# A change to a kernel

A Trainium2 kernel in raw Bass. Each change is traced through the code before it is run; then its result is given, and at the end why.

## The inputs

From the reference program:

~~~python
D_MODEL = 1024
BATCH = 1
SEQ = 2048
DEPTH = 1
GRID_W = 64
HEAD_DIM = 64
N_Q_HEADS = 8
N_KV_HEADS = 2
Q_PER_KV = N_Q_HEADS // N_KV_HEADS
ATTN_WIDTH = N_Q_HEADS * HEAD_DIM
KV_WIDTH = N_KV_HEADS * HEAD_DIM
N_FOURIER_GROUPS = 4
FOURIER_GROUP_DIM = 128
FOURIER_WIDTH = N_FOURIER_GROUPS * FOURIER_GROUP_DIM
IN_WIDTH = ATTN_WIDTH + 2 * KV_WIDTH + FOURIER_WIDTH + 2 * D_MODEL
ROPE_THETA = 10000.0
ROPE_PAIRS_PER_AXIS = HEAD_DIM // 4
Q_BLOCK = 128
D_FF = 2816
CONV_WIDTH = 3
NORM_EPS = 1e-6
kernel_name = "hybrid_gqa_fnet_convffn_block"
_drawn_inputs = setup_inputs
def setup_inputs(seed: int = 0) -> dict:
    key = jax.random.key(seed)
    ks = jax.random.split(key, 19)
    L = DEPTH
    def nrm(k, shape, scale):
        return jax.random.normal(k, shape, jnp.float32) * scale
    return {
        "x": nrm(ks[0], (BATCH, SEQ, D_MODEL), 1.0),
        "c": nrm(ks[1], (BATCH, D_MODEL), 1.0),
        "w_ada": nrm(ks[2], (L, D_MODEL, 6 * D_MODEL), 0.5 * D_MODEL ** -0.5),
        "b_ada": nrm(ks[3], (L, 6 * D_MODEL), 0.01),
        "mix_pre_g": 1.0 + nrm(ks[4], (L, D_MODEL), 0.02),
        "w_in": nrm(ks[5], (L, D_MODEL, IN_WIDTH), D_MODEL ** -0.5),
        "q_norm_g": 1.0 + nrm(ks[6], (L, HEAD_DIM), 0.02),
        "k_norm_g": 1.0 + nrm(ks[7], (L, HEAD_DIM), 0.02),
        "b_gate": nrm(ks[8], (L, 2 * D_MODEL), 0.01),
        "w_attn_branch": nrm(ks[9], (L, ATTN_WIDTH, D_MODEL), ATTN_WIDTH ** -0.5),
        "w_fourier_branch": nrm(ks[10], (L, FOURIER_WIDTH, D_MODEL), FOURIER_WIDTH ** -0.5),
        "w_out": nrm(ks[11], (L, D_MODEL, D_MODEL), D_MODEL ** -0.5),
        "mix_post_g": 1.0 + nrm(ks[12], (L, D_MODEL), 0.02),
        "ffn_pre_g": 1.0 + nrm(ks[13], (L, D_MODEL), 0.02),
        "w_up": nrm(ks[14], (L, D_MODEL, 2 * D_FF), D_MODEL ** -0.5),
        "conv_w": nrm(ks[15], (L, CONV_WIDTH, 2 * D_FF), CONV_WIDTH ** -0.5),
        "conv_b": nrm(ks[16], (L, 2 * D_FF), 0.01),
        "w_down": nrm(ks[17], (L, D_FF, D_MODEL), D_FF ** -0.5),
        "ffn_post_g": 1.0 + nrm(ks[18], (L, D_MODEL), 0.02),
    }
def setup_inputs(seed=0):
    import zlib
    import numpy as np
    out = dict(_drawn_inputs(seed))
    spreads = {}
    factors = {'b_ada': 3.787,
     'mix_pre_g': 8.0,
     'q_norm_g': 8.0,
     'k_norm_g': 8.0,
     'b_gate': 38.752,
     'mix_post_g': 8.0,
     'ffn_pre_g': 19.392,
     'conv_b': 40.302,
     'ffn_post_g': 33.136}
    for name, (base, spread) in spreads.items():
        noise = np.random.default_rng([zlib.crc32(name.encode()), seed]).standard_normal(out[name].shape)
        drawn = base * np.exp(spread * noise) if base else spread * noise
        out[name] = __import__('jax').numpy.asarray(drawn.astype(out[name].dtype))
    for name, factor in factors.items():
        out[name] = (out[name] * factor).astype(out[name].dtype)
    return out
~~~

## The kernel

This version passes the check below. Parts that the changes do not touch are left out, as marked.

~~~python
import math
from contextlib import ExitStack
import numpy as np
import concourse.bass as bass
from concourse import mybir
F32 = mybir.dt.float32
F32R = mybir.dt.float32r
ALU = mybir.AluOpType
ACT = mybir.ActivationFunctionType
AX = mybir.AxisListType
P = 128
D = 1024
S = 2048
KD = D // P
NT = S // P
BLK = 512
NB = S // BLK
HD = 64
NH = 8
NQC = NH * HD // P
NKV = 2
NG = 4
FW = NG * P
DFF = 2816
NP = DFF // P
# ... lines 26 to 31 left out
class Res:
# ... lines 33 to 46 left out
    def ps(self, name, shape, dt=F32):
        return self.ctx.enter_context(self.nc.psum_tensor(f"{self.tag}_{name}", shape, dt))
    def sem(self, name):
        handle = self.ctx.enter_context(self.nc.semaphore(f"{self.tag}_{name}"))
        self.sem_nums.append(handle.num)
        return handle
# ... lines 53 to 56 left out
def product3(pe, out, w_hi, w_lo, x_hi, x_lo, first, last):
    pe.matmul(out, w_hi, x_hi, start=first, stop=False)
    pe.matmul(out, w_hi, x_lo, start=False, stop=False)
    return pe.matmul(out, w_lo, x_hi, start=False, stop=last)
def load_constants(nc, ident_d, ident, ones):
    with Res(nc, "const") as r:
        loaded = r.sem("loaded")
        with r.block() as block:
            @block.sync
            def _(sp):
# ... lines 67 to 69 left out
            def _(dve):
# ... lines 71 to 80 left out
        self.bias = r.sb("ada_bias", [P, 6 * KD])
        self.gains = r.sb("ada_gains", [P, 2, KD])
# ... lines 83 to 88 left out
        self.s_small, self.s_row, self.s_out = r.sem("ada_small"), r.sem("ada_rows_loaded"), r.sem("ada_stored")
# ... lines 90 to 94 left out
    def load(self, sp, i, first=0, last=KD):
# ... lines 96 to 103 left out
        before = self.gates.index(part)
# ... lines 105 to 158 left out
def norm_phase(nc, tag, x_d, nblocks, ident, scale, shift, hT_hi, hT_lo, make_ada=None, c_d=None, c_act=None):
    TB = BLK // P
    RING = 4
    ON_DVE = (1, 4, 7)
    with Res(nc, tag) as r:
# ... lines 164 to 167 left out
        ps = r.ps("ps", [P, RING, BLK])
        s_x = [[r.sem(f"x{i}_{j}") for j in range(TB)] for i in range(2)]
# ... lines 170 to 185 left out
        with r.block() as block:
            @block.sync
            def _(sp):
# ... lines 189 to 205 left out
            def _(act):
                def root(b):
                    u = b % 2
                    for j in range(TB):
# ... lines 210 to 212 left out
                        act.activation(junk[:], x[u][:, j, :], ACT.Square, accum_out=sums[u][:, j:j + 1]).then_inc(s_sq, 1)
# ... lines 214 to 219 left out
                for b in range(nblocks):
# ... lines 221 to 224 left out
                    for n in range(b * KD, (b + 1) * KD):
# ... lines 226 to 229 left out
                        act.activation(full[:, n % RING, :], ps[:, n % RING, :], ACT.Identity,
                                       bias=shift[:, k:k + 1], scale=scale[:, k:k + 1]).then_inc(s_full, 1)
            @block.vector
            def _(dve):
# ... lines 234 to 261 left out
            def _(pool):
# ... lines 263 to 266 left out
            def _(pe):
# ... lines 268 to 280 left out
def f_phase(nc, w_f, hT_hi, hT_lo, f_d, make_ada):
    with Res(nc, "fin") as r:
        WS = 4
        w_st = r.sb("w_st", [P, WS, FW])
        w_hi = r.sb("w_hi", [P, KD, FW], F32R)
        w_lo = r.sb("w_lo", [P, KD, FW], F32R)
        out = r.sb("out", [P, 4, FW])
        ps = r.ps("ps", [P, 4, FW])
        s_w = [r.sem(f"w{i}") for i in range(WS)]
        s_hi, s_lo, s_mm, s_ev = (r.sem(n) for n in ("hi", "lo", "mm", "ev"))
        s_out = [r.sem(f"out{i}") for i in range(4)]
        ada = make_ada(r)
        ADA_AT = [3, 6, 9, 13]
        with r.block() as block:
            @block.sync
            def _(sp):
# ... lines 297 to 306 left out
                sp.wait_ge(ada.s_out, 32)
                for i in range(4):
                    sp.wait_ge(s_out[i], 16 * NT // 4)
            @block.vector
            def _(dve):
                for k in range(KD):
                    dve.wait_ge(s_w[k % WS], 16 * (k // WS + 1))
                    dve.tensor_copy(w_hi[:, k, :], w_st[:, k % WS, :]).then_inc(s_hi, 1)
                    dve.wait_ge(s_hi, k + 1)
                    dve.tensor_tensor(w_lo[:, k, :], w_st[:, k % WS, :], w_hi[:, k, :], ALU.subtract).then_inc(s_lo, 1)
# ... lines 317 to 320 left out
            def _(act):
                for t in range(NT):
                    act.wait_ge(s_mm, t + 1)
                    if t >= 4:
                        act.wait_ge(s_out[t % 4], 16 * (t // 4))
                    act.activation(out[:, t % 4, :], ps[:, t % 4, :], ACT.Copy).then_inc(s_ev, 1)
                    act.wait_ge(s_ev, t + 1)
                    act.dma_start(f_d[t], out[:, t % 4, :]).then_inc(s_out[t % 4], 16)
            @block.tensor
            def _(pe):
                for t in range(NT):
# ... lines 332 to 335 left out
                    for k in range(KD):
# ... lines 337 to 339 left out
                        m = product3(pe, ps[:, t % 4, :], hT_hi[:, k, cols], hT_lo[:, k, cols],
                                     w_hi[:, k, :], w_lo[:, k, :], k == 0, k == KD - 1)
                    m.then_inc(s_mm, 1)
def proj_phase(nc, w_z, hT_hi, hT_lo, b_gate, qk_g, rope_cos, rope_sin, head_mean_d, ident, f_d, qk_d, gates_d,
# ... lines 344 to 346 left out
    C1, C2, C3 = (math.cos(2 * math.pi * n / N1) for n in (1, 2, 3))
    NV = 53
# ... lines 349 to 354 stand in the diff
        w_lo = [r.sb(f"w_lo{i}", [P, KD, P], F32R) for i in range(2)]
        out = r.sb("out", [P, NB, BLK])
# ... lines 357 to 359 left out
        bg = r.sb("bg", [P, 2 * KD])
        gains = r.sb("gains", [P, NQC + 1])
# ... lines 362 to 367 left out
        q_hi = [nc.alloc_sbuf_tensor_at(f"proj_q_hi{i}", [P, S], F32R, offset=side_at + (2 + i) * S * 4) for i in range(2)]
        zg, sq, std, rot = (side[:, a, b * 2 * BLK:(b + 1) * 2 * BLK].rearrange("p (s q) -> p s q", s=2)
# ... lines 370 to 379 stand in the diff
            r.sem(n) for n in ("w_hi_made", "w_lo_made", "products", "zg_sq", "mean", "root", "rotated", "v_or_gate", "rope"))
        s_sw = [r.sem(f"pairs_swapped{i}") for i in range(2)]
# ... lines 382 to 385 left out
        s_un, s_mr, s_m2, s_mt, s_mc, s_mst = (
            r.sem(n) for n in ("max_scores", "max_read", "max_of_row", "max_turned", "max_row", "max_stored"))
# ... lines 388 to 398 stand in the diff
                def load(c, u):
                    sp.dma_start(w_st[:, u:u + 1, :, :],
                                 w_z[bass.ds(c, 1), :, :].rearrange("o p (k m) -> p o k m", k=KD)).then_inc(s_w[u], 16)
                load(0, 0)
                for dst, src in ((cos, rope_cos), (sin, rope_sin), (bg[:], b_gate), (gains[:], qk_g),
# ... lines 404 to 406 left out
                def swap_pairs(i):
                    sp.wait_ge(s_zg, i + 1)
                    for a in range(2):
                        sp.dma_start(rot[a:P:2, i % 2, :], zg[1 - a:P:2, i % 2, :]).then_inc(s_sw[i % 2], 16)
# ... lines 411 to 418 left out
                def load_q(g):
                    sp.dma_start(q_hi[g % 2][:].bitcast(F32), qk_d[0, g]).then_inc(s_q[g % 2], 16)
                def store_gate(j, n):
                    sp.wait_ge(s_out, NB * (j + 1) + n + 1)
# ... lines 423 to 429 left out
                for n in range(NB):
                    sp.wait_ge(s_st[n], 64)
                load_q(0)
                load_q(1)
                for j in range(2 * KD):
# ... lines 435 to 438 left out
                    if in_quarter == 0 and g:
                        sp.wait_ge(s_zst, 32 * g)
                        load_f(g)
                        if g + 1 < NG:
                            sp.wait_ge(s_un, NU * g)
# ... lines 444 to 455 left out
                sp.wait_ge(s_zst, 32 * NG)
# ... lines 457 to 460 left out
            def _(pool):
                for c in range(NQC + 1):
                    for n in range(NB):
                        cols = slice(n * BLK, (n + 1) * BLK)
                        pool.wait_ge(s_rhi, NB * c + n + 1)
                        pool.dma_start(qk_d[0, c, :, cols], hi_st[:, n, :].bitcast(F32)).then_inc(s_st[n], 16)
                        pool.wait_ge(s_rlo, NB * c + n + 1)
                        pool.dma_start(qk_d[1, c, :, cols], out[:, n, :]).then_inc(s_st[n], 16)
# ... lines 469 to 550 left out
                for n in range(NB):
                    pool.wait_ge(s_st[n], STORED)
            @block.scalar
            def _(act):
                def hi_part(c, i, u):
                    act.wait_ge(s_w[u], 16 * i + 16)
                    act.activation(w_hi[u][:], w_st[:, u, :, :], ACT.Copy).then_inc(s_hi, 1)
                def root(c, n):
# ... lines 559 to 561 left out
                    act.activation(std[:, n % 2, :], ps_ms[:, n % 2, :], ACT.Sqrt, bias=eps[:, 0:1]).then_inc(s_std, 1)
                def rotated_hi(i):
                    act.wait_ge(s_rot, i + 1)
                    act.activation(hi_st[:, i % NB, :], out[:, i % NB, :], ACT.Copy).then_inc(s_rhi, 1)
# ... lines 566 to 568 left out
                for c in range(NQC + 1):
                    if c:
                        act.wait_ge(s_mm, 4 * c)
                    hi_part(c + 1, (c + 1) // 2, (c + 1) % 2)
                    for n in range(NB):
# ... lines 574 to 581 stand in the diff
                            root(c, n - 1)
                    root(c, NB - 1)
                def next_hi(c):
# ... lines 585 to 587 left out
                rotated_hi(NROPE - 2)
                for n in range(NB):
                    if n == 1:
# ... lines 591 to 597 stand in the diff
                    for n in range(NB):
                        act.wait_ge(s_mm, 4 * (NQKV + j) + n + 1)
                        if j == 0:
# ... lines 601 to 607 stand in the diff
                    dve.wait_ge(s_hi, c + 1)
                    dve.tensor_tensor(w_lo[u][:], w_st[:, u, :, :], w_hi[u][:], ALU.subtract).then_inc(s_lo, 1)
                def rotated_lo(i):
# ... lines 611 to 616 left out
                for c in range(NQC + 1):
                    lo_part(c + 1, (c + 1) % 2)
                    for n in range(NB):
# ... lines 620 to 622 left out
                        zc, rc, sc = zg[:, n % 2, :], rot[:, n % 2, :], std[:, n % 2, :]
# ... lines 624 to 633 left out
                        if c:
                            dve.wait_ge(s_st[n], 32 * c)
# ... lines 636 to 638 left out
                def split_v(n):
                    src = ps_sw[:, n % 2, :].rearrange("p (t a d) -> p a t d", a=NKV, d=HD)
# ... lines 641 to 649 left out
                mx_of = mx.rearrange("p (a t q) -> p a t q", a=2, q=NB)
                def read_max(m):
                    g, i = divmod(m, NU)
                    tile, quarter = divmod(i, NB)
# ... lines 654 to 660 stand in the diff
                                          ALU.max).then_inc(s_m2, 1)
                for j in range(2 * KD):
# ... lines 663 to 669 stand in the diff
                dve.wait_ge(s_mt, 1)
# ... lines 671 to 686 stand in the diff
                    pe.wait_ge(s_zg, 4 * c + n + 1)
                    if c or n >= 2:
                        pe.wait_ge(s_rot, 4 * c + n - 1)
                    pe.matmul(ps_ms[:, n % 2, :], head_mean, sq[:, n % 2, :], start=True, stop=True).then_inc(s_ms, 1)
                for c in range(NQC + 2):
                    pe.wait_ge(s_lo, c + 1)
                    for n in range(NB):
                        if c:
                            pe.wait_ge(s_zg, 4 * (c - 1) + n + 1)
                        if c <= NQC and n >= 2:
# ... lines 697 to 703 stand in the diff
                        pe.wait_ge(s_rot, NROPE)
                    else:
                        pe.wait_ge(s_v, 4 * (n - 1))
                    for t in range(BLK // P):
                        m = pe.transpose(ps_sw[:, n % 2, t * P:(t + 1) * P], out[:, n, t * P:(t + 1) * P], ident[:])
                    m.then_inc(s_tr, 1)
                def max_scores(m):
                    g, i = divmod(m, NU)
                    tile, quarter = divmod(i, NB)
                    if i == 0:
                        pe.wait_ge(s_q[g % 2], 16 * (g // 2 + 1))
                    if m == 0:
                        pe.wait_ge(s_rot, NROPE)
# ... lines 717 to 734 stand in the diff
                pe.transpose(ps_ms[:, 0, 0:P], mx2, ident[:]).then_inc(s_mt, 1)
        return s_st
def fourier_phase(nc, heads, z_d, t_pos, t_chan, yT_d, used_sems):
    with Res(nc, "fft") as r:
# ... lines 739 to 744 left out
        yT = r.sb("yT", [P, 2, S])
        ps_g = r.ps("ps_g", [P, 2, BLK])
        ps_y = r.ps("ps_y", [P, 4, BLK])
        s_z = [[r.sem(f"z_loaded{i}_{a}") for a in range(2)] for i in range(2)]
        s_out = [r.sem(f"y_stored{i}") for i in range(2)]
        s_tp = [r.sem(f"tp_loaded{i}") for i in range(K1 // 3)]
        s_tc, s_tabs, s_g, s_ghi, s_glo, s_y, s_yev = (
            r.sem(n) for n in ("tc_loaded", "table_steps", "g", "g_hi_made", "g_lo_made", "y", "y_copied"))
        NBK = (K1 + 1) // 2
        PIECES = [(0, 3, False), (3, 3, False), (6, 3, False), (1, 4, True), (5, 3, True)]
        NY = len(PIECES)
        steps = [("G", 0, k) for k in range(K1)]
        for g in range(1, NG):
            steps += [("G", g, k) for k in range(K1)] + [("Y", g - 1, j) for j in range(NY)]
        steps += [("Y", NG - 1, j) for j in range(NY)]
        def width(b):
            return min(2, K1 - 2 * b)
        with r.block() as block:
            @block.sync
            def _(sp):
                def load_z(g):
                    if g >= 2:
                        sp.wait_ge(s_g, NBK * (g - 1))
                    for a in range(2):
                        for part, dst in enumerate((z_hi, z_lo)):
# ... lines 770 to 778 stand in the diff
                    if k == 0:
                        load_z(0)
                sp.dma_start(tc_st[:], t_chan).then_inc(s_tc, 16)
                for g in range(1, NG):
                    load_z(g)
                sp.wait_ge(heads.s_zero, heads.FIRST_ROWS)
# ... lines 785 to 792 stand in the diff
            def _(act):
                def high_part(g, b):
                    act.wait_ge(s_g, NBK * g + b + 1)
                    if g >= 2:
                        act.wait_ge(s_y, NY * (g - 1))
                    m = width(b)
                    act.activation(g_hi[:, g % 2, :, 2 * b:2 * b + m, :].rearrange("p c k m -> p k c m"),
                                   ps_g[:, (NBK * g + b) % 2, 0:m * 2 * P].rearrange("p (k c m) -> p k c m", k=m, c=2),
                                   ACT.Copy).then_inc(s_ghi, 1)
                def copy_y(g, j):
                    kk, m, mirrored = PIECES[j]
                    at = yT[:, g % 2, :].rearrange("p (k2 k1) -> p k1 k2", k1=N1)
                    act.wait_ge(s_y, NY * g + j + 1)
                    if g >= 2:
                        act.wait_ge(s_out[g % 2], 16 * (g // 2))
                    src = ps_y[:, (NY * g + j) % 4, 0:m * P].rearrange("p (k m) -> p k m", k=m)
                    dst = at[:, kk:kk + m, :]
# ... lines 810 to 818 stand in the diff
            def _(pool):
                heads.rows_of_k(pool)
# ... lines 821 to 823 left out
            def _(dve):
# ... lines 825 to 840 left out
                for n, (kind, g, i) in enumerate(steps):
# ... lines 842 to 848 left out
            def _(pe):
# ... lines 850 to 866 left out
                def y_products(g, j):
# ... lines 868 to 873 left out
                    if n >= 4:
                        pe.wait_ge(s_yev, n - 3)
# ... lines 876 to 879 left out
                    product3(pe, at, tc_hi[:, sine], tc_lo[:, sine], g_hi[:, g % 2, 1, kk:kk + m, :],
                             g_lo[:, g % 2, 1, kk:kk + m, :], False, True).then_inc(s_y, 1)
                for kind, g, i in steps:
                    (g_products if kind == "G" else y_products)(g, i)
class Heads:
# ... lines 885 to 891 left out
    def load_kv(self, sp, a):
        rows = slice(a * HD, (a + 1) * HD)
# ... lines 894 to 897 left out
    def load_q(self, sp, h):
        u, c, rows = h % 2, h // 2, slice(h % 2 * HD, (h % 2 + 1) * HD)
# ... lines 900 to 914 left out
def attention_phase(nc, heads, ones, o_d, sums_d):
    KP = NT // 2
# ... lines 917 to 919 left out
    LAG = 4
    LO_LAG = 2
    RING = 8
    SCALE = HD ** -0.5
    with Res(nc, "att") as r:
# ... lines 925 to 939 left out
        s_sum, s_rc, s_oc = (r.sem(n) for n in ("sum", "sum_copied", "o_copied"))
        s_st = [r.sem(f"o_stored{i}") for i in range(2)]
# ... lines 942 to 945 left out
        with r.block() as block:
            @block.sync
            def _(sp):
                def store(b):
# ... lines 950 to 952 left out
                    for half in range(2):
                        sp.dma_start(o_d[half, h, :, cols], o_sb[half * HD:(half + 1) * HD, b % 2, :]).then_inc(s_st[b % 2], 16)
# ... lines 955 to 965 left out
                for i in range(2):
                    sp.wait_ge(s_st[i], 16 * NBLK)
                    sp.wait_ge(s_rst[i], 8 * NBLK)
            @block.scalar
            def _(act):
                def exp(s):
# ... lines 972 to 975 left out
                    act.activation(prob[:, s % RING, :], ps_s[:, s % 3, :], ACT.Exp, scale=SCALE).then_inc(s_exp, 1)
                def hi(s):
# ... lines 978 to 980 left out
                    act.activation(prob_hi[:, s % LAG, :], prob[:, s % RING, :], ACT.Copy).then_inc(s_hi, 1)
                def copies(b):
# ... lines 983 to 985 left out
                    act.activation(row[:, b % 2, :], ps_r[0:1, :], ACT.Copy).then_inc(s_rc, 1)
                    act.wait_ge(s_pv, KP * (b + 1))
                    if b >= 2:
                        act.wait_ge(s_st[b % 2], 32 * (b // 2))
                    act.activation(o_sb[:, b % 2, :], ps_o[:], ACT.Copy).then_inc(s_oc, 1)
                def sum_hi(b):
# ... lines 992 to 994 left out
                    act.activation(acc_hi[:, b % 2, :], acc[:, b % 2, 0:BLK], ACT.Copy).then_inc(s_fold, 1)
# ... lines 996 to 1007 left out
            def _(dve):
# ... lines 1009 to 1040 left out
            def _(pe):
# ... lines 1042 to 1089 left out
                for s in range(NS + LAG):
                    ahead = s > KP and s % KP == LAG + 1
# ... lines 1092 to 1099 left out
        self.nc, self.tag, self.at = nc, tag, at
# ... lines 1101 to 1109 left out
        self.at = first + (self.at - first + ROW - 1) // ROW * ROW
        return made
class Second:
    SLOTS = NT // 2 + 1
    def __init__(self, nc, r, w_up, h_d, ident, scale, shift):
        self.h_d, self.ident, self.scale, self.shift = h_d, ident, scale, shift
# ... lines 1116 to 1128 left out
        self.ps_a = r.ps("ps_a", [P, 2, 2, BLK])
        self.ps_b = r.ps("ps_b", [P, 4, BLK])
        self.s_y, self.s_x1 = r.sem("y"), r.sem("x1")
# ... lines 1132 to 1135 left out
        self.s_hst_last = [r.sem(f"last_h_stored{i}") for i in range(4)]
# ... lines 1137 to 1143 left out
class Norm2:
    TB = BLK // P
    def __init__(self, sec, x1, stats, staged, stored, first, junk, banks):
        self.sec, self.x1, self.staged, self.junk, self.banks = sec, x1, staged, junk, banks
# ... lines 1148 to 1184 left out
    def slot(self, b, k):
        use, u = divmod(KD * b + k - self.first, self.slots)
        return u, use, self.staged[:, 2 * u, :], self.staged[:, 2 * u + 1, :]
# ... lines 1188 to 1196 left out
    def low(self, dve, b, k):
        s = self.sec
        _, _, full, hi = self.slot(b, k)
        dve.wait_ge(s.s_hi, KD * b + k + 1)
        dve.tensor_tensor(full.bitcast(F32R), full, hi.bitcast(F32R), ALU.subtract).then_inc(s.s_lo, 1)
    def store(self, act, b, k):
        s = self.sec
        u, _, full, hi = self.slot(b, k)
# ... lines 1205 to 1208 left out
def mixing(nc, r, sec, x_d, w_branch, w_out_d, o_d, sums_d, rec_d, yT_d, gates_d, gate_rows, x1_d):
# ... lines 1210 to 1235 left out
    ps_b, ps_y = sec.ps_a, sec.ps_b[:].rearrange("p (a c) q -> p a (c q)", a=2)
# ... lines 1237 to 1242 left out
    s_st, s_y, s_x1 = sec.s_x1st, sec.s_y, sec.s_x1
# ... lines 1244 to 1246 left out
        r.sem(n) for n in ("w_hi_made", "w_lo_made", "act_steps", "branch", "merge_steps"))
# ... lines 1248 to 1332 left out
    def scalar(act):
# ... lines 1334 to 1339 left out
        def merged_hi(b, m):
# ... lines 1341 to 1343 left out
            act.activation(mg_hi[:, m, :], gate[:, m % 2, 0, :], ACT.Copy).then_inc(s_mg, 1)
        def body(b):
            for m in range(KD):
                if m < KD - 1 and (m or not b):
                    branch_hi(KD * b + m + 1)
                if b == 0:
                    act.wait_ge(s_wo[m % 2], 16 * (m // 2 + 1))
                    act.activation(wo_hi[:, m, :], x[:, m % 2, :], ACT.Copy).then_inc(s_wohi, 1)
# ... lines 1352 to 1368 left out
            for j in range(TB):
                n = TB * b + j
                act.wait_ge(s_y, n + 1)
# ... lines 1372 to 1386 left out
    def vector(dve):
# ... lines 1388 to 1425 left out
        def merge(b, m):
# ... lines 1427 to 1430 left out
            if m == 0 and b:
                dve.wait_ge(s_y, TB * b)
            ga, gf = gate[:, m % 2, 0, :], gate[:, m % 2, 1, :]
            dve.tensor_tensor(ga, ps_b[:, m % 2, 0, :], ga, ALU.mult).then_inc(s_mg, 1)
            dve.tensor_tensor(gf, ps_b[:, m % 2, 1, :], gf, ALU.mult).then_inc(s_mg, 1)
# ... lines 1436 to 1486 left out
    def tensor(pe):
        for b in range(NB):
# ... lines 1489 to 1504 left out
            for j in range(TB):
                n = TB * b + j
                rows = slice(j * P, (j + 1) * P)
# ... lines 1508 to 1520 left out
                q.then_inc(s_y, 1)
    return sync, gpsimd, scalar, vector, tensor
class UpWeights:
# ... lines 1524 to 1526 left out
        self.w_hi, self.w_lo = (place.sb(n, [P, 2, KD, P], F32R) for n in ("wu_hi", "wu_lo"))
        self.after = place.at
        self.s_w = [r.sem(f"wu_loaded{i}") for i in range(2)]
        self.s_whi, self.s_wlo = r.sem("wu_hi_made"), r.sem("wu_lo_made")
    def load(self, sp, i, j):
        if i:
            sp.wait_ge(self.s_wlo, 2 * i + j - 1)
        sp.dma_start(self.st[:, j, :], self.w_up[2 * (i % NP) + j]).then_inc(self.s_w[j], 16)
# ... lines 1535 to 1538 left out
    def low_part(self, dve, i, j):
        dve.wait_ge(self.s_whi, 2 * i + j + 1)
        dve.tensor_tensor(self.w_lo[:, j, :, :].rearrange("p k m -> p (k m)"), self.st[:, j, :],
                          self.w_hi[:, j, :, :].rearrange("p k m -> p (k m)"), ALU.subtract).then_inc(self.s_wlo, 1)
def feeding(nc, r, sec, w_dn, conv, gate_rows, gk_d, x1_d, out_d):
    NCV = HALF + 1
    G0 = P - 1
    NI = 2 * NP
    TILES, FIRST_TILE, OFF = (NT // 2 - 1, NT // 2 + 1), (0, NT // 2 - 1), (P, 0)
    SLOTS = sec.SLOTS
# ... lines 1549 to 1551 left out
    def half_of(i):
        return i // NP
    def tiles(i):
        return 0 if i == NI - 2 else TILES[half_of(i)]
    def downs(i):
        return 2 * sum(tiles(k) for k in range(i))
    def slot(half, t):
        return (FIRST_TILE[half] + t) % SLOTS
# ... lines 1560 to 1565 left out
    cw = low.sb("cw", [P, 2 * NP, 4])
    carry = low.sb("carry", [P, 2 * NP, 2])
    sums, std, rstd = (low.sb(n, [P, NT]) for n in ("sums", "std", "rstd"))
# ... lines 1569 to 1575 left out
    y = sec.y
    ps_u, ps_d = sec.ps_a, sec.ps_b
    LB = NB - 1
# ... lines 1579 to 1585 stand in the diff
        r.sem(n) for n in ("up", "u_copied", "conv_steps", "conv", "gelu", "g", "g_hi_made", "g_lo_made"))
    s_gst, s_gk = ([r.sem(f"{n}{v}") for v in range(2)] for n in ("g_stored", "g_loaded"))
    s_dn, s_y, s_sq, s_std, s_rstd, s_n, s_o, s_last = (
        r.sem(n) for n in ("down", "y_added", "squares", "root", "rstd", "scaled", "out", "last_out"))
    def sync(sp):
        sp.wait_ge(sec.s_y, NT)
        def load_dn(i):
            if i:
                sp.wait_ge(s_dlo, i)
            sp.dma_start(wd_st[:], w_dn[i % NP]).then_inc(s_wd, 16)
        def keep_columns(i):
            sp.wait_ge(s_glo, i + 1)
            for part, g in enumerate((g_hi, g_lo)):
                sp.dma_start(gk_d[i, part], g[:, i % 2, HALF:HALF + G0].bitcast(F32)).then_inc(s_gst[i % 2], 16)
        def load_columns(i):
            sp.wait_ge(s_dn, downs(i - 1))
            sp.wait_ge(s_gst[i % 2], 32 * (NP // 2))
            for part, g in enumerate((g_hi, g_lo)):
                sp.dma_start(g[:, i % 2, 0:G0].bitcast(F32), gk_d[i - NP, part]).then_inc(s_gk[i % 2], 16)
# ... lines 1605 to 1608 left out
        def finish(half):
            first, n = FIRST_TILE[half], TILES[half]
            for t in range(first, first + n):
                if t == NT - 1:
                    for c in range(2):
                        cols = slice(c * BLK, (c + 1) * BLK)
                        sp.wait_ge(s_last, c + 1)
# ... lines 1616 to 1622 stand in the diff
        load_dn(0)
        sp.dma_start(g2[:], gate_rows).then_inc(s_g2, 16)
        for i in range(NI):
            if i == NP:
                load_columns(i)
            if i + 1 < NI:
                for j in range(2):
                    wu.load(sp, i + 1, j)
            if i == NP:
                finish(0)
            if i % NP == NP - 1:
                for j in range(BLK // P):
                    sp.wait_ge(sec.s_x1st[j], 16 * NB)
                for t in range(2):
                    load_x1(FIRST_TILE[half_of(i)] + t)
            if i == NP - 1:
                sp.wait_ge(s_up, 4 * NP)
                for u in range(2):
                    sp.wait_ge(sec.s_hst[u], 32 * KD // 2 * (NB - 1))
                for u in range(4):
                    sp.wait_ge(sec.s_hst_last[u], 32 * KD // 4)
                for k in range(KD):
                    sec.load_h(sp, 1, k)
            if i + 1 < NI:
                load_dn(i + 1)
            if half_of(i) == 0:
                keep_columns(i)
# ... lines 1650 to 1656 stand in the diff
        pool.memset(u[:, :, HALF + 2:HALF + 3], 0.0).then_inc(s_init, 1)
    def scalar(act):
        def copy_up(i, j, n):
            act.wait_ge(s_up, 4 * i + 2 * j + n + 1)
            if i:
                act.wait_ge(s_cd, 2 * (i - 1) + j + 1)
            act.activation(u[:, j, 2 + n * BLK:2 + (n + 1) * BLK], ps_u[:, j, n, :], ACT.Copy).then_inc(s_u, 1)
        def g_free(i):
# ... lines 1665 to 1670 stand in the diff
                if k > first:
                    norm2.store(act, LB, k - 1)
            norm2.store(act, LB, last - 1)
        def body(i):
            for j in range(2):
                if i == NP:
                    act.wait_ge(s_up, 4 * i + 2 * j + 2)
                    wu.high_part(act, i + 1, j)
                for n in range(2):
# ... lines 1680 to 1685 stand in the diff
            act.wait_ge(s_cd, 2 * i + 1)
            act.activation(cv[:, 0, :], cv[:, 0, :], ACT.Gelu_apprx_tanh).then_inc(s_ge, 1)
            act.wait_ge(s_g, i + 1)
            act.activation(g_hi[:, i % 2, G0:G0 + NCV], cv[:, 0, :], ACT.Copy).then_inc(s_ghi, 1)
            if i < 2:
                norm2_units(4 * i, 4 * i + 4)
        def finish(half):
            done = downs(NP * (half + 1) - 1)
            for t in range(TILES[half]):
                k = FIRST_TILE[half] + t
                act.wait_ge(s_y, done + 2 * t + 2)
                if k:
                    act.wait_ge(s_sq, k)
                act.activation(junk[:], y[:, slot(half, t), :], ACT.Square, accum_out=sums[:, k:k + 1]).then_inc(s_sq, 1)
                act.wait_ge(s_sq, k + 1)
                act.activation(std[:, k:k + 1], sums[:, k:k + 1], ACT.Sqrt, bias=eps[:, 0:1], scale=1.0 / D)\
                    .then_inc(s_std, 1)
        wu.high_part(act, 0, 1)
        act.wait_ge(sec.s_x1, NT)
        norm2.squares(act, LB, 3)
        norm2.root(act, LB)
        for i in range(NI):
            body(i)
            if i % NP == NP - 1:
                finish(half_of(i))
    def vector(dve):
        def convolve(i, j):
            n = CS * i + 4 * j
            c = 2 * (i % NP) + j
# ... lines 1715 to 1717 left out
            if half_of(i) == 0:
# ... lines 1719 to 1733 left out
        def add_tile(i, t):
            for n in range(2):
# ... lines 1736 to 1751 stand in the diff
            k = FIRST_TILE[half] + t
            at = y[:, slot(half, t), :]
# ... lines 1754 to 1756 left out
            if k < NT - 1:
# ... lines 1758 to 1766 left out
            dve.wait_ge(s_x[k % 2], 16 * (NT // 2))
            for c in range(2):
                cols = slice(c * BLK, (c + 1) * BLK)
                dve.wait_ge(s_n, NT + c)
                dve.tensor_tensor(at[:, cols], at[:, cols], x1[:, k % 2, cols], ALU.add).then_inc(s_last, 1)
        def body(i):
            next_weights = i + 1 < NI
            if i == NP:
                dve.wait_ge(s_g2, 16)
                for t in range(2):
                    norm_tile(0, t)
                wu.low_part(dve, i + 1, 0)
# ... lines 1779 to 1787 stand in the diff
            convolve(i, 1)
            dve.wait_ge(s_ge, i + 1)
# ... lines 1790 to 1799 left out
            if i == NP:
                for t in range(2, TILES[0]):
                    norm_tile(0, t)
        def finish(half):
            n = TILES[half]
            for t in range(n):
                add_tile(NP * (half + 1) - 1, t)
                if half and t:
                    norm_tile(half, t - 1)
            if half:
                norm_tile(half, n - 1)
# ... lines 1811 to 1820 left out
    def tensor(pe):
# ... lines 1822 to 1851 left out
        def down_ready(i):
            pe.wait_ge(s_dlo, i + 1)
            pe.wait_ge(s_glo, i + 1)
            if i == 0:
                pe.wait_ge(sec.s_hi, KD * NB)
            if i >= NP:
                pe.wait_ge(s_gk[i % 2], 32 * ((i - NP) // 2 + 1))
        def down_group(i, q, first, last):
            t, n = divmod(q, 2)
            at = OFF[half_of(i)] + t * P
            g, cols, bank = slice(at, at + P), slice(n * BLK, (n + 1) * BLK), downs(i) + q
            if first and bank >= 4:
                pe.wait_ge(s_y, bank - 3)
            return product3(pe, ps_d[:, bank % 4, :], g_hi[:, i % 2, g], g_lo[:, i % 2, g],
                            wd_hi[:, i % 2, cols], wd_lo[:, i % 2, cols], first, last)
        def down(i):
            down_ready(i)
# ... lines 1869 to 1883 stand in the diff
            down(i)
        for i in range(3, NP):
            up(i)
            down(i - 1)
        up_as_h_comes(NP, 0, KD // 2)
        down(NP - 1)
        up_as_h_comes(NP, KD // 2, KD)
        for i in range(NP + 1, NI - 1):
            up(i)
            down(i - 1)
        up(NI - 1)
        last_downs()
    return sync, gpsimd, scalar, vector, tensor
def second_phase(r, mix, feed):
    with r.block() as block:
        @block.sync
        def _(sp):
# ... lines 1901 to 1903 left out
        def _(pool):
# ... lines 1905 to 1907 left out
        def _(act):
# ... lines 1909 to 1911 left out
        def _(dve):
# ... lines 1913 to 1915 left out
        def _(pe):
            mix[4](pe)
            feed[4](pe)
def program(nc, x, c, w_ada, b_cols, b_ada, pre_g, post_g, w_f, w_z, b_gate, qk_g, w_branch, w_out, w_up, conv, w_dn,
# ... lines 1920 to 1926 left out
    yT_d = scratch("yT", [NG, P, S])
# ... lines 1928 to 1936 left out
    with Res(nc, "keep") as keep:
# ... lines 1938 to 1951 left out
        with Res(nc, "heads") as shared:
            heads = Heads(shared, qk_d, v_d, m_d)
            fourier_phase(nc, heads, z_d, t_pos, t_chan, yT_d, range(first_sem, kept[0].num))
# ... lines 1955 to 2030 left out
~~~

## The check

Each version is built for the chip and then run in the instruction-level simulator with its race detector on. The run must end, and the outputs must be finite and agree with the reference within bounds. A version can fail by a data race, a semaphore race, a deadlock, NaN or inf, wrong values, a read of memory that it has not written, or a refusal by the build. The simulator fills memory that was never written with NaN and refuses most reads of bytes that still belong to an earlier tile. The race detector takes semaphore waits and drains, with what follows from them, as order. Queue order serves between TensorE's matmuls and transposes, except in the row-tile case below; on another engine it does not order a compute instruction's write after an earlier compute instruction's read, whatever the distance. It also counts as data races, when nothing orders them, two engines on one PSUM bank and 32-partition quadrant, reads included; two matmuls from different row tiles of one tiling mode into one bank and quadrant; and two Pool instructions in which different Q7 cores both read or both write the same 16 partitions, the cores being counted from each operand's start partition. A wait on an engine's compute instruction covers its earlier compute instructions. Most reads of SBUF or PSUM bytes last written under another tensor's name are refused, padding included.

## Change 1, to the kernel above

~~~diff
--- before.py
+++ after.py
@@ -349,6 +349,7 @@
     PER = 2 * KD // NG
     NC = NQKV + 2 * KD
     NU = NT * NB
+    UNITS = 3
     with Res(nc, "proj") as r:
         w_st = r.sb("w_st", [P, 2, KD, P])
         w_hi = [r.sb(f"w_hi{i}", [P, KD, P], F32R) for i in range(2)]
@@ -370,10 +371,11 @@
                             for a in (2, 3) for b in (0, 1))
         z, eo = (side[:, a, :].rearrange("p (n c) -> p n c", n=N1) for a in range(2))
         k_hi = hi_st[:].rearrange("p n c -> p (n c)")
-        ps = r.ps("ps", [P, NB, BLK])
+        ps_a, ps_b = (r.ps(f"ps{i}", [P, 2, BLK]) for i in range(2))
         ps_ms = r.ps("ps_ms", [P, 2, BLK])
         ps_sw = r.ps("ps_sw", [P, 2, BLK])
-        ps_m = [ps_ms, ps_sw]
+        ps_m = [ps_ms, ps_sw, ps_b]
+        ps = [ps_a[:, 0, :], ps_a[:, 1, :], ps_b[:, 0, :], ps_b[:, 1, :]]
         s_c, s_eps = r.sem("consts"), r.sem("eps_written")
         s_w = [r.sem(f"w_loaded{i}") for i in range(2)]
         s_hi, s_lo, s_mm, s_zg, s_ms, s_std, s_rot, s_out, s_rope = (
@@ -388,11 +390,12 @@
         s_gst = [r.sem(f"gate_stored{n}") for n in range(NB)]
         s_st = [r.pool_dma_sem(f"rotated_stored{n}") for n in range(NB)]
         STORED = 32 * (NQC + 1)
-        units = [[] for _ in range(NB * 2 * KD)]
+        units = [[[] for _ in range(KD)] for _ in range(NB * 2 * KD)]
         FIRST_OF, GROUPS_OF = [NB, 0, 0, 0], [NB * PER - NB, NB * PER, NB * PER, NB * PER - 3]
         for m in range(NG * NU):
             g, i = divmod(m, NU)
-            units[NB * PER * g + FIRST_OF[g] + i * GROUPS_OF[g] // NU].append(m)
+            n, k = divmod(i // UNITS * GROUPS_OF[g] * KD // -(-NU // UNITS), KD)
+            units[NB * PER * g + FIRST_OF[g] + n][k].append(m)
         with r.block() as block:
             @block.sync
             def _(sp):
@@ -574,8 +577,8 @@
                         act.wait_ge(s_mm, 4 * c + n + 1)
                         if c or n >= 2:
                             act.wait_ge(s_rot, 4 * c + n - 1)
-                        act.activation(zg[:, n % 2, :], ps[:, n, :], ACT.Copy, scale=gains[:, c:c + 1])
-                        act.activation(sq[:, n % 2, :], ps[:, n, :], ACT.Square).then_inc(s_zg, 1)
+                        act.activation(zg[:, n % 2, :], ps[n], ACT.Copy, scale=gains[:, c:c + 1])
+                        act.activation(sq[:, n % 2, :], ps[n], ACT.Square).then_inc(s_zg, 1)
                         if c or n >= 2:
                             rotated_hi(4 * c + n - 2)
                         if n:
@@ -591,7 +594,7 @@
                         rotated_hi(NROPE - 1)
                     act.wait_ge(s_mm, 4 * (NQC + 1) + n + 1)
                     act.wait_ge(s_st[n], STORED)
-                    act.activation(out[:, n, :], ps[:, n, :], ACT.Copy).then_inc(s_out, 1)
+                    act.activation(out[:, n, :], ps[n], ACT.Copy).then_inc(s_out, 1)
                 for j in range(2 * KD):
                     if NQKV + j + 1 < NC:
                         next_hi(NQKV + j)
@@ -601,7 +604,7 @@
                             act.wait_ge(s_tr, n + 1)
                         else:
                             act.wait_ge(s_gst[n], 16 * j)
-                        act.activation(out[:, n, :], ps[:, n, :], ACT.Sigmoid, bias=bg[:, j:j + 1]).then_inc(s_out, 1)
+                        act.activation(out[:, n, :], ps[n % 2], ACT.Sigmoid, bias=bg[:, j:j + 1]).then_inc(s_out, 1)
             @block.vector
             def _(dve):
                 def lo_part(c, u):
@@ -654,7 +657,7 @@
                     dve.wait_ge(s_un, m + 1)
                     if g and i == 0:
                         dve.wait_ge(s_m2, g)
-                    dve.tensor_reduce(mx_of[:, :, tile, quarter], ps_m[m % 2][:], AX.X, ALU.max).then_inc(s_mr, 1)
+                    dve.tensor_reduce(mx_of[:, :, tile, quarter], ps_m[m % UNITS][:], AX.X, ALU.max).then_inc(s_mr, 1)
                     if i == NU - 1:
                         dve.wait_ge(s_mr, m + 1)
                         dve.tensor_reduce(mx2[:, 2 * NT * g:2 * NT * (g + 1)], mx.rearrange("p (t q) -> p t q", q=NB), AX.X,
@@ -663,7 +666,7 @@
                     for n in range(NB):
                         if n == 1 and NQKV + j + 1 < NC:
                             lo_part(NQKV + j + 1, (j + 1) % 2)
-                        for m in units[NB * j + n]:
+                        for m in sum(units[NB * j + n], []):
                             read_max(m)
                         if j == 0:
                             split_v(n)
@@ -671,16 +674,15 @@
                 dve.tensor_scalar(mrow[:], ps_ms[:, 0, 0:P], -1.0, None, ALU.mult).then_inc(s_mc, 1)
             @block.tensor
             def _(pe):
-                def block_products(n, u, between=()):
+                def block_products(n, u, bank, between=KD * [()]):
                     for k in range(KD):
-                        m = product3(pe, ps[:, n, :], w_hi[u][:, k, :], w_lo[u][:, k, :],
+                        m = product3(pe, ps[bank], w_hi[u][:, k, :], w_lo[u][:, k, :],
                                      hT_hi[:, k, n * BLK:(n + 1) * BLK], hT_lo[:, k, n * BLK:(n + 1) * BLK],
                                      k == 0, k == KD - 1)
                         if k == KD - 1:
                             m.then_inc(s_mm, 1)
-                        for i, unit in enumerate(between):
-                            if (i // 2 + 1) * KD // ((len(between) + 1) // 2) == k + 1:
-                                max_scores(unit)
+                        for unit in between[k]:
+                            max_scores(unit)
                 def rope_products(c, n):
                     if c == 0 and n == 0:
                         pe.wait_ge(s_c, 16 * 5)
@@ -697,7 +699,7 @@
                             rope_products(c, n - 2)
                         if c and n < 2:
                             rope_products(c - 1, n + 2)
-                        block_products(n, c % 2)
+                        block_products(n, c % 2, n)
                 def turn_v(n):
                     pe.wait_ge(s_out, n + 1)
                     if n < 2:
@@ -717,18 +719,21 @@
                         pe.wait_ge(s_rhi, NROPE)
                     if m == 1:
                         pe.wait_ge(s_v, 4 * NB)
-                    if m >= 2:
-                        pe.wait_ge(s_mr, m - 1)
+                    if m == 2:
+                        pe.wait_ge(s_out, NB)
+                    if m >= UNITS:
+                        pe.wait_ge(s_mr, m - UNITS + 1)
                     for a in range(2):
                         rows = slice(a * HD, (a + 1) * HD)
-                        q = pe.matmul(ps_m[m % 2][:, a, :], q_hi[g % 2][rows, tile * P:(tile + 1) * P],
+                        q = pe.matmul(ps_m[m % UNITS][:, a, :], q_hi[g % 2][rows, tile * P:(tile + 1) * P],
                                       k_hi[rows, quarter * BLK:(quarter + 1) * BLK], start=True, stop=True)
                     q.then_inc(s_un, 1)
                 for j in range(2 * KD):
                     pe.wait_ge(s_lo, NQKV + j + 1)
                     for n in range(NB):
-                        pe.wait_ge(s_out, NB * j + n + 1)
-                        block_products(n, j % 2, units[NB * j + n])
+                        i = NB * j + n
+                        pe.wait_ge(s_out, NB + i - 1 if i >= 2 else i + 1)
+                        block_products(n, j % 2, n % 2, units[i])
                         if j == 0:
                             turn_v(n)
                 pe.wait_ge(s_m2, NG)
@@ -770,9 +775,6 @@
                             halves = lambda z: z.rearrange("p (b a n) -> p a b n", a=2, b=2)[:, a]
                             sp.dma_start(halves(dst[:, g % 2, :, :].rearrange("p n c -> p (n c)").bitcast(F32)),
                                          halves(z_d[part, g])).then_inc(s_z[g % 2][a], 16)
-                def store_y(g):
-                    sp.wait_ge(s_yev, NY * (g + 1))
-                    sp.dma_start(yT_d[g], yT[:, g % 2, :]).then_inc(s_out[g % 2], 16)
                 sp.sem_clear(used_sems)
                 for k in range(0, K1, 3):
                     sp.dma_start(tp_st[:, k:k + 3, :], t_pos[:, k:k + 3, :]).then_inc(s_tp[k // 3], 16)
@@ -785,8 +787,6 @@
                 heads.load_kv(sp, 0)
                 heads.load_q(sp, 0)
                 heads.load_kv(sp, 1)
-                for g in range(NG):
-                    store_y(g)
                 for i in range(2):
                     sp.wait_ge(s_out[i], 16 * NG // 2)
             @block.scalar
@@ -810,9 +810,14 @@
                     if mirrored:
                         dst = at[:, N1 - kk - m + 1:N1 - kk + 1, :][:, ::-1, ::-1]
                     act.activation(dst, src, ACT.Copy).then_inc(s_yev, 1)
+                def store_y(g):
+                    act.wait_ge(s_yev, NY * (g + 1))
+                    act.dma_start(yT_d[g], yT[:, g % 2, :]).then_inc(s_out[g % 2], 16)
                 for kind, g, i in steps:
                     if kind == "Y":
                         copy_y(g, i)
+                        if i == NY - 1:
+                            store_y(g)
                     elif i % 2 or i == K1 - 1:
                         high_part(g, i // 2)
             @block.gpsimd
@@ -1579,7 +1584,8 @@
     norm2 = Norm2(sec, y[:, SLOTS - 4:SLOTS, :], sec.stats[:], y[:, 0:4, :].rearrange("p a (c q) -> p (a c) q", q=BLK),
                   sec.s_hst_last, LB, junk[:], ps_d)
     s_x = [r.sem(f"x_loaded{i}") for i in range(2)]
-    s_st = r.sem("out_stored")
+    s_stored = [r.sem(f"out_stored{t}") for t in range(TILES[0])]
+    s_st = r.sem("second_half_stored")
     s_cw, s_wd, s_init, s_g2 = (r.sem(n) for n in ("conv_loaded", "wd_loaded", "init", "g2_loaded"))
     s_whi, s_wlo, s_dhi, s_dlo = wu.s_whi, wu.s_wlo, r.sem("wd_hi_made"), r.sem("wd_lo_made")
     s_up, s_u, s_cs, s_cd, s_ge, s_g, s_ghi, s_glo = (
@@ -1616,7 +1622,7 @@
                         sp.dma_start(out_d[t][:, cols], y[:, t % SLOTS, cols]).then_inc(s_st, 16)
                     continue
                 sp.wait_ge(s_o, t + 1)
-                sp.dma_start(out_d[t], y[:, t % SLOTS, :]).then_inc(s_st, 16)
+                sp.dma_start(out_d[t], y[:, t % SLOTS, :]).then_inc(s_st if half else s_stored[t], 16)
                 if t + 2 < first + n:
                     load_x1(t + 2)
         sp.dma_start(cw[:], conv).then_inc(s_cw, 16)
@@ -1650,7 +1656,9 @@
             elif i + 1 < NI:
                 load_columns(i + 1)
         finish(1)
-        sp.wait_ge(s_st, 16 * (NT + 1))
+        for t in range(TILES[0]):
+            sp.wait_ge(s_stored[t], 16)
+        sp.wait_ge(s_st, 16 * (TILES[1] + 1))
     def gpsimd(pool):
         pool.wait_ge(sec.s_y, NT)
         pool.memset(u[:, :, 0:2], 0.0).then_inc(s_init, 1)
@@ -1665,6 +1673,18 @@
             if i >= 2:
                 act.wait_ge(s_dn, downs(i - 1))
                 act.wait_ge(s_gst[i % 2], 32 * min(i // 2, NP // 2))
+        def take_down(i):
+            half = half_of(i)
+            if half == 0:
+                for u in range(4):
+                    act.wait_ge(sec.s_hst_last[u], 32 * KD // 4)
+            for t in range(tiles(i)):
+                if half and slot(half, t) < TILES[0]:
+                    act.wait_ge(s_stored[slot(half, t)], 16)
+                for n in range(2):
+                    q = downs(i) + 2 * t + n
+                    act.wait_ge(s_dn, q + 1)
+                    act.activation(y[:, slot(half, t), n * BLK:(n + 1) * BLK], ps_d[:, q % 4, :], ACT.Copy).then_inc(s_y, 1)
         def norm2_units(first, last):
             for k in range(first, last):
                 norm2.full_and_hi(act, LB, k)
@@ -1680,6 +1700,10 @@
                     copy_up(i, j, n)
                 if i + 1 < NI and i != NP:
                     wu.high_part(act, i + 1, j)
+            if i == 2:
+                take_down(0)
+            if i == NP + 1:
+                take_down(NP)
             act.wait_ge(s_wd, 16 * i + 16)
             g_free(i)
             act.activation(wd_hi[:, i % 2, :], wd_st[:], ACT.Copy).then_inc(s_dhi, 1)
@@ -1736,16 +1760,8 @@
                 q = downs(i) + 2 * t + n
                 at = y[:, slot(half_of(i), t), n * BLK:(n + 1) * BLK]
                 dve.wait_ge(s_dn, q + 1)
-                if i % NP:
-                    dve.tensor_tensor(at, at, ps_d[:, q % 4, :], ALU.add).then_inc(s_y, 1)
-                else:
-                    dve.tensor_copy(at, ps_d[:, q % 4, :]).then_inc(s_y, 1)
+                dve.tensor_tensor(at, at, ps_d[:, q % 4, :], ALU.add).then_inc(s_y, 1)
         def add_down(i):
-            if i == 0:
-                for u in range(4):
-                    dve.wait_ge(sec.s_hst_last[u], 32 * KD // 4)
-            if i == NP:
-                dve.wait_ge(s_st, 16 * TILES[0])
             for t in range(tiles(i)):
                 add_tile(i, t)
         def norm_tile(half, t):
@@ -1779,9 +1795,7 @@
             convolve(i, 0)
             if next_weights and i != NP:
                 wu.low_part(dve, i + 1, 0)
-            if i == 2:
-                add_down(0)
-            if i % NP > 1 or i == NP + 1:
+            if i % NP > 1:
                 add_down(i - 1)
             if next_weights:
                 wu.low_part(dve, i + 1, 1)
@@ -1869,15 +1883,15 @@
             for q in range(2 * tiles(i)):
                 down_group(i, q, True, True).then_inc(s_dn, 1)
         def last_downs():
-            i, n, ahead = NI - 2, 2 * TILES[1], 4
+            i, n, banks, ahead = NI - 2, 2 * TILES[1], 4, 2
             down_ready(i)
-            for q in range(n + ahead):
-                if q == ahead:
-                    down_ready(i + 1)
-                if q >= ahead:
-                    down_group(i + 1, q - ahead, False, True).then_inc(s_dn, 1)
-                if q < n:
-                    down_group(i, q, True, False)
+            for q in range(banks):
+                down_group(i, q, True, False)
+            down_ready(i + 1)
+            for q in range(n):
+                down_group(i + 1, q, False, True).then_inc(s_dn, 1)
+                if banks <= q + ahead < n:
+                    down_group(i, q + ahead, True, False)
         for i in range(3):
             up(i)
         for i in range(2):
~~~

### Trace

1. The hunks in order.
   - proj: `UNITS = 3`. `ps` becomes `ps_a` and `ps_b`, two banks each, with a four-entry AP list. `ps_m` gains `ps_b`.
   - `units` is split by `k`.
   - The Act reads of `ps` are re-indexed; gates read `ps[n % 2]`.
   - DVE reads `ps_m[m % UNITS]` and flattens `units`.
   - PE: `block_products` takes a bank and places units by `k`. `max_scores` waits `s_out` and `s_mr` anew. Gate blocks wait `NB + i - 1`.
   - fft: `store_y` moves from SP to Act.
   - feeding: `s_stored[7]` is split from `s_st`, with new final waits. `take_down` on Act replaces DVE's first-chunk copy, so `s_y` is now incremented by Act and DVE.
   - `last_downs` opens its groups differently.

2. PSUM space in proj: `ps_a` 2 + `ps_b` 2 + `ps_ms` 2 + `ps_sw` 2 = 8 banks, exactly the eight the Trainium skill's PSUM page gives. Each list entry is a 512-column fp32 AP, one bank. It fits.

3. Unit indices. PER = 4, NU = 64, and there are 22 triples. For g=0 the last triple gives 21·12·8//22 = 91, so n=11, k=3, list 4+11=15. For g=3 it gives 21·13·8//22 = 99, so n=12, k=3, list 60 of 64. `sum(units[...], [])` joins the lists by `k`, which keeps the order in which PE issues, and within a block `k` never falls as m grows, so that is also the order of m.

4. Can a gate block overwrite an unread bank? The v copies give `s_out` 1..4 and gate block i gives 5+i. Blocks 0 and 1 wait 1 and 2, which are the v reads of banks 0 and 1. Block 2 waits 5, the read of gate block 0. Middle block 30 waits 33, the read of block 28. Last block 63 waits 66, the read of block 61. Each covers the same bank two blocks back. Block 2's wait for 5 needs `s_tr` 1, which `turn_v(0)` supplied before it. No cycle.

5. Ring of three. Unit 2 first uses `ps_b`, last read by the v copies n=2,3, and `s_out >= NB` covers them. Unit 3 waits `s_mr` 1, the read of unit 0; unit 255 waits 253, the read of unit 252. DVE's `read_max` in block i waits on no `s_mm` of that block. Its `lo_part` at n=1 needs Act's next high part; the body of `next_hi` is left out and unchanged. Units use banks separate from the open gate group, and the halves `a` go to separate banks, so row tiles do not share one. The final transpose follows `s_m2 >= NG`. Closed.

6. `store_y` on Act waits `s_yev` 5(g+1), so its own copies have completed. `copy_y` for g=2 waits `s_out[0] >= 16`, issued after g=0, and the g=2 store comes later still. SP's end wait is 32 per semaphore, two stores each. Act may issue a DMA to DRAM from SBUF. Closed.

7. Output counts. Half 0 stores tiles 0..6, one each on `s_stored[t]`. Half 1 stores tiles 7..14 (8) plus two column halves of tile 15: 10 DMAs, matching `16 * (TILES[1] + 1)` = 160. In `take_down(NP)` the slots are 7, 8, 0..6, and slots below 7 wait on their own store. Closed.

8. `last_downs`: n=18. Groups 0..3 open; after closing q=2, group 4 opens in bank 4 ahead and waits for the evacuation of group 0. At q=15 group 17 opens. Groups 16 and 17 close without new opens. Nothing in the loop needs a later close. Closed.

9. `take_down(0)`. Act in `body(2)` does the copy_ups and high parts, then 14 copies, q=0..13, each `act.wait_ge(s_dn, q + 1)` with `.then_inc(s_y, 1)`. DVE in `body(2)` does `convolve(2, 0)`, `low_part(3, 0)`, then `add_down(1)`, q=14..27, each only `dve.wait_ge(s_dn, q + 1)` and again `.then_inc(s_y, 1)`. PE runs `down(0)` then `down(1)` back to back, with `pe.wait_ge(s_y, bank - 3)`.

10. Is DVE's q=14 after all of Act's copies? PE writes group 14 after `s_y >= 11`, so Act copies 0..10 are complete; copies 11, 12 and 13 need not be. DVE then passes `s_dn >= 15` and may increment `s_y` while Act still owes three. The old DVE code did `add_down(0)` before `add_down(1)` on one engine, so its increments came in order of q.

11. Does another wait order them? `convolve(2, 0)` depends on the up copies that Act made before `take_down`, though part of its text is left out. `low_part(3, 0)` waits `s_whi`, raised by high parts also made before `take_down`. `dve.wait_ge(s_ge, i + 1)` depends on Act's gelu after `take_down`, but it stands after `add_down(i - 1)`. `down_ready(1)` waits `s_dlo` and `s_glo` at 2, both from earlier work. Nothing printed orders copies 11..13 before DVE's increment.

12. Consequence at PE's group 15: `bank - 3` = 12 is meant as copy 11 out of bank 3. The twelfth increment can be Act's copy 11 or DVE's add of q=14. With the latter, PE would overwrite bank 3 while Act may still read q=11. Group 17's wait for 14 has the same ambiguity: Act copy 13, or a DVE add. Further on, DVE q=26 (tile 6, n=0) is guarded by `s_y >= 23`; DVE has given 12 of those, so only 11 of Act's are implied and copy 12 to the same y bytes is not. Data hazards follow from the same hole.

13. The second hand-over, `take_down(NP)`: Act's `finish(0)` waits all DVE adds first. DVE's next adds, for chunk NP+1, come in `body(NP + 2)`, after DVE's `s_ge` wait in `body(NP + 1)`, which follows `take_down(NP)`. That one is ordered; only the first hand-over is open.

14. Weighing: proj, fft, stores and `last_downs` close. The certain structural fault is that `s_y` is incremented by Act and DVE with no order between increments 12..14, while PE waits on those values. In likely timing the copies finish soon enough for values to be right, and it is the ambiguous wait that a detector meets first, ahead of the later data hazard in y. The forecast is a semaphore race on `s_y` during chunk 1 of the down products, with a reported data race as the alternative.

Verdict before the run: it fails with a semaphore race (chance of passing: 7 in 100).

### Result

The version failed with a semaphore race.

~~~text
SemaphoreRace: DVE (I-16863) increments semaphore 178:feed_y_added from 14 to 15 and is not ordered after PE (I-21800)'s wait for it >= 12, which can be met by Activation (I-15018) (incremented it to 12) and also by this update: on hardware the wait may pass after either.
~~~

## Trying a fix

Steps 10 and 12 found this. The message's PE wait for 12 is group 15's `bank - 3`; Activation's increment to 12 is copy 11, and DVE's 14 to 15 is its add of q=14. DVE must wait for all `downs(1)` = 14 Act increments before adding.

~~~diff
--- before.py
+++ after.py
@@ -1763,4 +1763,6 @@
                 dve.tensor_tensor(at, at, ps_d[:, q % 4, :], ALU.add).then_inc(s_y, 1)
         def add_down(i):
+            if i == 1:
+                dve.wait_ge(s_y, downs(1))
             for t in range(tiles(i)):
                 add_tile(i, t)
~~~

Only Act raises `s_y` up to 14, so DVE's first add follows every copy, for PE's waits and for the bytes of `y`. Group 13 needs only `s_y >= 10`, so Act's copies finish without DVE's adds and no cycle appears. The second hand-over is ordered by `finish(0)` and `s_ge`. The remaining risk is a later fault in `take_down(NP)`, the stores or `last_downs`, which this race may have hidden. Chance of passing: 87 in 100.

The patched version passed the check.

The run confirms that the wait closes the race and that nothing printed deadlocks on it; the patched version was not run on a chip. It cures the fault. What it gives up is the overlap of DVE's first adds with Activation's copies 11 to 13, while `take_down` stays on Activation. "DVE must wait" is too strong: a separate semaphore for Activation's copies, waited on by PE, could also part the counts.

## Why change 1 failed

Where the increments are equal, as here, a wait for at least a count may be met by any increment that is ordered neither after the wait nor after the increments it counted. Before the change, DVE did both `add_down(0)` and `add_down(1)`, in sequence, which protected these lines.

The results on a chip could also be wrong, though this was not run. If DVE's increment comes first, PE may write bank 3 while Activation reads it. The Trainium skill's PSUM page says such access is not arbitrated, raises `PSUM_COLLISION` and can return wrong data.

The trace in hindsight. The forecast was right. Steps 10 and 12 decided it.

Two side remarks are false. Step 4 says each wait covers "the same bank two blocks back"; for gate blocks 0 and 1, banks 0 and 1 were last used by v blocks n=0 and n=1, four blocks back. Step 8 says "group 4 opens in bank 4"; `bank % 4` with the start 668 gives bank 0.

Step 12's second hazard, q=26 against copy 12 on the same `y` bytes, recounts correctly (23 - 12 = 11). The patched version's wait for 14 closes it too. Step 13's reading of the second hand-over agrees with the pass, since the patch adds no wait there. Steps 5 and 11 leaned partly on left-out lines.

To carry over. When part of a sequence of increments on one semaphore moves to another engine, check, for each wait on an intermediate count, that every increment it does not count is ordered after the wait or after the increments it counts, since the count may otherwise be met by either engine. Ordering the second engine's first increment after the first engine's last, as here, is one way.
